# A change to a kernel

A Trainium2 kernel in raw Bass. Each change is traced through the code before it is run; then its result is given, and at the end why.

## The inputs

From the reference program:

~~~python
D_MODEL = 2048
BATCH = 1
SEQ = 512
DEPTH = 1
GLA_HEADS = 4
GLA_KEY_WIDTH = D_MODEL // 2
GLA_VAL_WIDTH = D_MODEL
GLA_DK = GLA_KEY_WIDTH // GLA_HEADS
GLA_DV = GLA_VAL_WIDTH // GLA_HEADS
GLA_GATE_RANK = 16
GLA_GATE_NORMALIZER = 16.0
GLA_CHUNK = 64
CONV_CHANNELS = D_MODEL
CONV_KERNEL = 31
PEER_HEADS = 8
PEER_N_KEYS = 128
PEER_N_EXPERTS = PEER_N_KEYS * PEER_N_KEYS
PEER_DKEY = 256
PEER_HALF = PEER_DKEY // 2
PEER_TOPK = 16
PEER_TOKEN_BLOCK = 128
EPS = 1e-6
IN_SIZES = (GLA_KEY_WIDTH, GLA_KEY_WIDTH, GLA_VAL_WIDTH, GLA_VAL_WIDTH,
            GLA_GATE_RANK, GLA_GATE_RANK, 2 * CONV_CHANNELS, D_MODEL, D_MODEL)
IN_WIDTH = 2 * GLA_KEY_WIDTH + 2 * GLA_VAL_WIDTH + 2 * GLA_GATE_RANK + 2 * CONV_CHANNELS + 2 * D_MODEL
kernel_name = "hybrid_gla_conformer_peer_encoder"
_drawn_inputs = setup_inputs
def setup_inputs(seed: int = 0) -> dict:
    key = jax.random.key(seed)
    ks = jax.random.split(key, 24)
    L, D = DEPTH, D_MODEL
    def nrm(k, shape, scale):
        return jax.random.normal(k, shape, jnp.float32) * scale
    return {
        "x": nrm(ks[0], (BATCH, SEQ, D), 1.0),
        "norm1_g": 1.0 + nrm(ks[1], (L, D), 0.02),
        "w_in": nrm(ks[2], (L, D, IN_WIDTH), D ** -0.5),
        "gla_gk_fwd_w": nrm(ks[3], (L, GLA_GATE_RANK, GLA_KEY_WIDTH), GLA_GATE_RANK ** -0.5),
        "gla_gk_fwd_b": nrm(ks[4], (L, GLA_KEY_WIDTH), 0.1),
        "gla_gk_bwd_w": nrm(ks[5], (L, GLA_GATE_RANK, GLA_KEY_WIDTH), GLA_GATE_RANK ** -0.5),
        "gla_gk_bwd_b": nrm(ks[6], (L, GLA_KEY_WIDTH), 0.1),
        "gla_onorm_g": 1.0 + nrm(ks[7], (L, GLA_HEADS, GLA_DV), 0.02),
        "gla_w_o": nrm(ks[8], (L, GLA_VAL_WIDTH, D), GLA_VAL_WIDTH ** -0.5),
        "conv_w": nrm(ks[9], (L, CONV_KERNEL, CONV_CHANNELS), CONV_KERNEL ** -0.5),
        "conv_b": nrm(ks[10], (L, CONV_CHANNELS), 0.01),
        "conv_ln_g": 1.0 + nrm(ks[11], (L, CONV_CHANNELS), 0.02),
        "conv_ln_b": nrm(ks[12], (L, CONV_CHANNELS), 0.01),
        "conv_w_pw2": nrm(ks[13], (L, CONV_CHANNELS, D), CONV_CHANNELS ** -0.5),
        "w_out": nrm(ks[14], (L, D, D), D ** -0.5),
        "norm2_g": 1.0 + nrm(ks[15], (L, D), 0.02),
        "peer_w_q": nrm(ks[16], (L, D, PEER_HEADS * PEER_DKEY), D ** -0.5),
        "peer_keys": nrm(ks[17], (L, PEER_HEADS, 2, PEER_N_KEYS, PEER_HALF), PEER_HALF ** -0.5),
        "peer_u": nrm(ks[18], (L, PEER_N_EXPERTS, D), D ** -0.5),
        "peer_v": nrm(ks[19], (L, PEER_N_EXPERTS, D), PEER_HEADS ** -0.5),
        "final_norm_g": 1.0 + nrm(ks[20], (D,), 0.02),
    }
def setup_inputs(seed=0):
    import zlib
    import numpy as np
    out = dict(_drawn_inputs(seed))
    spreads = {}
    factors = {'gla_gk_fwd_b': 3.084,
     'gla_gk_bwd_b': 3.06,
     'gla_onorm_g': 46.358,
     'conv_b': 4.042,
     'conv_ln_g': 40.974,
     'conv_ln_b': 80.518,
     'final_norm_g': 23.715,
     'norm2_g': 15.858}
    for name, (base, spread) in spreads.items():
        noise = np.random.default_rng([zlib.crc32(name.encode()), seed]).standard_normal(out[name].shape)
        drawn = base * np.exp(spread * noise) if base else spread * noise
        out[name] = __import__('jax').numpy.asarray(drawn.astype(out[name].dtype))
    for name, factor in factors.items():
        out[name] = (out[name] * factor).astype(out[name].dtype)
    return out
~~~

## The kernel

This version passes the check below. Parts that the changes do not touch are left out, as marked.

~~~python
import concourse.bass as bass
from concourse import mybir
from contextlib import ExitStack
import numpy as np
P = 128
F32 = mybir.dt.float32
U32 = mybir.dt.uint32
I32 = mybir.dt.int32
ALU = mybir.AluOpType
ACT = mybir.ActivationFunctionType
AX = mybir.AxisListType
D = 2048
T = 512
KT = D // P
NB = T // P
HEADS = 4
DK = 256
DV = 512
MT = DK // P
RANK = 16
TAPS = 31
PAD = TAPS // 2
EPS = 1e-6
PH = 8
# ... lines 25 to 40 left out
KEEP = P - PAD
TN = T1 - PAD
TILE = 2048
# ... lines 44 to 49 stand in the diff
SB_MB0 = SB_MA0 + 32
SB_OUT0 = SB_MB0 + 32
SB_WQ0 = SB_OUT0 + 16
# ... lines 53 to 69 left out
WHOLE = WHOLE_UNITS * TOP
# ... lines 71 to 120 left out
class Chain:
    def __init__(self, eng, sem):
        self.eng, self.sem, self.n = eng, sem, 0
    def enter(self):
        self.start = self.n
    def leave(self):
        self.wait()
        self.eng.sem_inc(self.sem, self.start - self.n)
# ... lines 129 to 137 left out
def hold(eng, sem, value, passed):
    eng.wait_ge(sem, value)
    eng.sem_inc(passed, 1)
def hybrid_block(nc, x, x_t, col_rows, w_in, w_v, w_ga, w_gb, w_gk, gk_f_w, gk_b_w, w_o, w_oq, w_pw2, w_pwq, w_out, norm2_g, w_q,
# ... lines 142 to 145 left out
    with ctx:
        def sb(name, shape, dt=F32):
            return ctx.enter_context(nc.sbuf_tensor(name, shape, dt))
        def sem(name):
            return ctx.enter_context(nc.semaphore(name))
        def view(t, off, *shape):
            n = 1
            for s in shape:
                n *= s
            a = t[:, off:off + n]
            if len(shape) == 2:
                a = a.rearrange("p (a b) -> p a b", b=shape[1])
            elif len(shape) == 3:
                a = a.rearrange("p (a b c) -> p a b c", b=shape[1], c=shape[2])
            return a
        arena_h = sb("arena_h", [P, KT * T])
        arena_o = sb("arena_o", [P, KT * T])
        YB = KT * T
        YB = KT * T
        RU, MG = YB, YB + 2 * SLOTS * D
        SG = MG + 4096
        arena_c = sb("arena_c", [P, SG + 1932])
        wring = sb("wring", [P, RING * TILE])
# ... lines 169 to 175 left out
        ones_d = gate_all[:, PH:2 * PH, :].rearrange("p u k -> p (u k)")
        hT = view(arena_h, 0, KT, T)
        h2T = view(arena_h, 0, KT, T)
        oT = view(arena_o, 0, KT, T)
        x2 = view(arena_o, 0, KT, T)
# ... lines 181 to 188 stand in the diff
            for d in shape:
                n *= d
            a = view(arena_c, o_[0], *shape)
            o_[0] += n
            return a
        qT = take(MT, T)
        kT = take(MT, T)
        v_tok = take(NB, DV)
# ... lines 197 to 199 left out
        pair_w = take(NB, T)
# ... lines 201 to 204 left out
        t_e = take(T)
        sq_o = take(NB, T)
        rstd_o = take(T)
        dec = take(4, 4)
        dif = take(4)
        later = take(P)
# ... lines 211 to 217 stand in the diff
        tmp0 = view(arena_c, RU + 4096, 512)
        mg0 = view(arena_c, RU + 6144, 4, 512)
        rstd0 = view(arena_c, RU + 1792, P)
# ... lines 221 to 312 left out
        def landed(n):
            if n < WHOLE:
                return uv_ready[n % SLOTS], 16 * (n // SLOTS + 1)
            s, turn = (n - WHOLE) % SLOTS2, (n - WHOLE) // SLOTS2 + 1
# ... lines 317 to 328 left out
        ps = [ctx.enter_context(nc.psum_tensor(f"bank{n}", [P, 512], F32)) for n in range(8)]
# ... lines 330 to 337 left out
        w_in_slot = [sem(f"w_slot{s}") for s in range(RING)]
        w_used = sem("w_used")
# ... lines 340 to 344 left out
        n1_mm = sem("n1_mm")
        n1_ms = sem("n1_ms")
        n1_root = sem("n1_root")
# ... lines 348 to 363 stand in the diff
        sc_done = sem("sc_done")
        o_mm = sem("o_mm")
        o_sum = sem("o_sum")
        o_ms = sem("o_ms")
        o_root = sem("o_root")
        o_added = sem("o_added")
        o_stat = sem("o_stat")
# ... lines 371 to 378 left out
        og0 = dict(mm=sem("og0_mm"), sig=sem("og0_sig"), used=sem("og0_used"))
        og1 = dict(mm=sem("og1_mm"), sig=sem("og1_sig"), used=sem("og1_used"))
        ln0, ln1 = ({what: sem(f"ln{n}_{what}")
# ... lines 382 to 389 left out
        out0 = dict(mm=sem("out0_mm"), free=sem("out0_free"))
        out1 = dict(mm=sem("out1_mm"), free=sem("out1_free"))
        out2 = dict(mm=sem("out2_mm"), free=sem("out2_free"))
# ... lines 393 to 436 left out
        def slot_all(n):
            return wring[:, (n % RING) * TILE:(n % RING + 1) * TILE]
        def w_tile(n):
# ... lines 440 to 445 stand in the diff
        def reach_flat(m, first, count):
            at = m * NB * NB + first
            return reach[:, at:at + count, :].rearrange("p b t -> p (b t)")
        @block.sync
        def _(sp):
            sp.dma_start(cols[:], col_rows).then_inc(cols_in, 16)
            sp.dma_start(wgk, w_gk).then_inc(wgk_in, 16)
            for c in range(4):
                sp.dma_start(hT[:, 4 * c:4 * c + 4, :], x_t[:, 4 * c:4 * c + 4, :]).then_inc(x_in[c], 16)
            def load(n, i, per, src):
                hold(sp, w_used, i * per + (n + 1), sp_passed)
                sp.dma_start(slot_all(n), src).then_inc(w_in_slot[n % RING], 16)
            def loads(n, i, per, w, at, count):
                for m in range(count):
                    load(n + m, i, per, piece(w, at + m))
# ... lines 461 to 467 stand in the diff
                    loads(first + 2, i, 4, w_val, i * 2 + o_val, 2)
            def row_loads(first, w, o):
                with sp.Fori(0, KT // 4) as i:
                    loads(first, i, 4, w, i * 4 + o, 4)
# ... lines 472 to 525 left out
        def _(pool):
            G = nc.gpsimd
            G.memset(ident[:], 0.0).then_inc(const_step, 1)
# ... lines 529 to 531 left out
            G.memset(ones_d, 1.0 / D).then_inc(consts, 1)
            G.memset(later, 1.0).then_inc(const_step, 1)
# ... lines 534 to 536 left out
            G.memset(reset, 1.0).then_inc(const_step, 1)
            pool.wait_ge(const_step, 3)
            G.memset(reset.rearrange("p (c t) -> p c t", t=P)[:, :, 0:1], 0.0).then_inc(consts, 1)
            G.iota(iota_i, pattern=[[1, TOP]], base=0, channel_multiplier=0).then_inc(const_step, 1)
            pool.wait_ge(const_step, 4)
            G.tensor_copy(iota16[:], iota_i).then_inc(consts, 1)
            for b in range(NB2):
                G.iota(row_base_i[:, b:b + 1], pattern=[[1, 1]], base=b * P * PITCH, channel_multiplier=PITCH)\
# ... lines 545 to 550 stand in the diff
                pool.wait_ge(idx_ready, U + 1)
                for k in range(TOP):
                    n = U * TOP + k
                    pool.wait_ge(row_used, n + 1)
# ... lines 555 to 572 left out
        def _(act):
            A = nc.scalar.activation
            for c in range(4):
                act.wait_ge(x_in[c], 16)
                for m in range(2):
                    two_of = slice(4 * c + 2 * m, 4 * c + 2 * m + 2)
                    A(sq_x[:, two_of, :], hT[:, two_of, :], ACT.Square).then_inc(n1_sq, 1)
            act.wait_ge(n1_ms, 1)
            A(rstd_x, rstd_x, ACT.Sqrt).then_inc(n1_root, 1)
# ... lines 582 to 591 stand in the diff
                    bias = cols[:, bass.ds(h * MT + (8 * (u // 2) + u % 2), 1), R_GK]
                    A(t_abs, ps[u][:], ACT.Abs, bias=bias).then_inc(z_exp, 1)
                    act.wait_ge(z_exp, h * 8 + (2 * u + 1))
                    A(t_abs, t_abs, ACT.Exp, scale=-1.0).then_inc(z_exp, 1)
                    act.wait_ge(z_exp, h * 8 + (2 * u + 2))
                    A(t_abs, t_abs, ACT.Ln, bias=1.0).then_inc(z_ln, 1)
                    act.wait_ge(z_dif, h * 4 + (u + 1))
                    A(t_e, t_d, ACT.Exp, scale=1.0 / 16 if fwd else -1.0 / 16).then_inc(z_dec, 1)
                    A(dec[:, u, 0:3], dif[:, 0:3], ACT.Exp, scale=1.0 / 16).then_inc(z_dec, 1)
# ... lines 601 to 609 stand in the diff
                for e in range(NB):
                    act.wait_ge(o_mm, h * 4 + (e + 1))
                    A(sq_o[:, e, :], ps[e][:], ACT.Square).then_inc(o_sum, 1)
                act.wait_ge(o_ms, h + 1)
                A(rstd_o, rstd_o, ACT.Sqrt).then_inc(o_root, 1)
            def two(bank, w):
# ... lines 616 to 624 left out
            act.dma_start(gbc2, norm2_g.broadcast_to([P, D])).then_inc(gbc_in, 16)
            act.dma_start(keysT, keys.rearrange("p (h n) -> p h n", n=NK)).then_inc(keys_in, 16)
            def og0_silu(n):
                act.wait_ge(og0["mm"], n + 1)
# ... lines 629 to 642 left out
            def ln_out(ln, t, lo, hi):
                A(cv[:, t, lo:hi], cv[:, t, lo:hi], ACT.Silu, bias=cols[:, t, R_LB:R_LB + 1],
                  scale=cols[:, t, R_LG:R_LG + 1]).then_inc(ln["act"], 1)
# ... lines 646 to 654 left out
            for g in range(4):
                act.wait_ge(mg0_tr, g + 1)
                A(mgT0[:, 4 * g:4 * g + 4, :], by_tile(ps[2 + g][:]), ACT.Copy).then_inc(mg0_ev, 1)
# ... lines 658 to 662 left out
            def norm2_out(b):
                for g in range(4):
# ... lines 665 to 667 left out
                    A(dst[:, 4 * g:4 * g + 4, :],
                      ps[n % 8][:].rearrange("p (k t) -> p k t", t=P), ACT.Copy).then_inc(n2_ev, 1)
            def queries_out(hg, m, nb, qh):
                for c in range(2):
                    act.wait_ge(pq_mm, hg * 2 + (c + 1))
                    A(qh[:, c, 0:nb * P], ps[4 * m + c][:, 0:nb * P], ACT.Copy).then_inc(pq_ev, 1)
            def scores_out(hg, m, nb, scores, scale=1.0):
                for c in range(2):
                    act.wait_ge(s_mm, hg * 2 + (c + 1))
                    A(scores(c), ps[4 * m + 2 + c][:, 0:nb * NK].rearrange("p (b n) -> p b n", n=NK),
                      ACT.Copy, scale=scale).then_inc(s_ev, 1)
# ... lines 679 to 684 left out
            def expert(U, k):
# ... lines 686 to 694 left out
                A(act_w[:, one], act_g[:, one], ACT.Copy, scale=gate_all[:, bass.ds(U, 1), k]).then_inc(w_ready, 1)
# ... lines 696 to 712 left out
            def first_taps(j):
                act.wait_ge(pair["glu1"]["use"], 2 * j + 4)
                for m in range(2):
                    t = 2 * j + m
                    A(cv[:, t, P:T], upad1[:, m, 0:T1], ACT.Identity, bias=cols[:, t, R_CB:R_CB + 1],
                      scale=cols[:, t, R_CW:R_CW + 1]).then_inc(tap1, 1)
            def og1_silu(j, s):
                for m in range(2):
                    act.wait_ge(og1["mm"], 4 * j + 2 * s + m + 1)
                    bank = ps[4 + 2 * s + m][:, 0:T1]
# ... lines 723 to 839 left out
            def gains_load():
                act.wait_ge(mix1_free, 1)
                act.dma_start(gbc_f, final_g.rearrange("(a d) -> a d", a=1).broadcast_to([P, D])).then_inc(gbc_in, 16)
            def dots_out(g):
# ... lines 844 to 847 left out
                for b in range(NB2):
                    A(dots_sb[:, m, b * 512:b * 512 + 512], ps[4 + 2 * m + b][:], ACT.Copy).then_inc(u_ev, 1)
# ... lines 850 to 852 left out
            for s in range(2, STEPS):
                if s >= len(EARLY):
                    expert(s // TOP, s % TOP)
                if s >= WHOLE:
# ... lines 857 to 860 left out
                    A(diag1[:, s % SLOTS, :], ident[:], ACT.Copy, scale=act_w[:, k:k + 1]).then_inc(diag1_ready, 1)
# ... lines 862 to 875 left out
            for q in (2, 3):
                part = slice(q * 512, (q + 1) * 512)
                A(y_last[:, part], y_last[:, part], ACT.Copy, scale=small[:, 63:64]).then_inc(fin_y_act, 1)
        @block.vector
        def _(dve):
# ... lines 881 to 886 left out
            for name, p in pair.items():
                dve.sem_inc(p["use"], 1 if name == "glu0" else 2)
            dve.sem_inc(og1["used"], 4)
            for o in (out0, out1):
                dve.sem_inc(o["free"], 2)
            dve.sem_inc(out2["free"], 4)
            dve.sem_inc(row_used, SLOTS)
            dve.sem_inc(u_ev, 4)
# ... lines 895 to 908 left out
            V.tensor_scalar(rstd_x, ps[0][:], EPS, None, ALU.add).then_inc(n1_ms, 1)
            dve.wait_ge(n1_root, 1)
            chain.step(V.reciprocal(rstd_x, rstd_x))
            for k in range(KT):
                if k % 4 == 0:
# ... lines 914 to 925 stand in the diff
                    dve.wait_ge(z_exp, h * 8 + (2 * u + 1))
                    chain.step(V.tensor_scalar(t_l, ps[u][:], bias, 0.0, ALU.add, ALU.min))
                    dve.wait_ge(z_ln, h * 4 + (u + 1))
                    chain.step(V.tensor_tensor(t_l, t_l, t_abs, ALU.subtract))
                    chain.step(V.tensor_tensor_scan(t_b, reset, t_l, 0.0, ALU.mult, ALU.add))
                    b3 = t_b.rearrange("p (c t) -> p c t", t=P)
                    src = b3
                    if d:
                        chain.step(V.tensor_tensor(t_l, t_b, t_l, ALU.subtract))
                        src = t_l.rearrange("p (c t) -> p c t", t=P)
                    ref = src[:, :, REF]
                    chain.mark(V.tensor_tensor(t_d.rearrange("p (c t) -> p c t", t=P), src,
                                               src[:, :, REF:REF + 1].broadcast_to([P, NB, P]), ALU.subtract))
                    chain.step(V.tensor_tensor(dif, b3[:, :, P - 1], ref, ALU.subtract))
# ... lines 940 to 946 stand in the diff
                        q_all = q_back[:, m, :].rearrange("p (c t) -> p c t", t=P)
                    chain.mark(V.tensor_tensor(q_all, qT[:, m, :].rearrange("p (c t) -> p c t", t=P),
                                               t_e.rearrange("p (c t) -> p c t", t=P), ALU.mult))
                    chain.wait()
                    V.tensor_tensor(km[:, d, m, :], kT[:, m, :], t_d, ALU.mult).then_inc(z_qk, 1)
                    for lag in (1, 2, 3):
# ... lines 953 to 960 left out
                            step = dec[:, u, lag - 1:3]
                        ins = V.tensor_tensor(far, near, step.unsqueeze(2).broadcast_to([P, n, P]), ALU.mult)
                        if lag < 3:
# ... lines 964 to 969 stand in the diff
                        .then_inc(sc_done, 1)
                for e in range(1, NB):
                    dve.wait_ge(o_sum, h * 4 + (e + 1))
                    ins = V.tensor_tensor(sq_o[:, 0, :], sq_o[:, 0, :], sq_o[:, e, :], ALU.add)
                    if e < NB - 1:
                        chain.step(ins)
# ... lines 976 to 982 stand in the diff
                    V.scalar_tensor_tensor(oT[:, bass.ds(h * 4 + e, 1), :].rearrange("p a t -> p (a t)"), ps[e][:],
                                           cols[:, bass.ds(h * 4 + e, 1), R_ON], rstd_o, ALU.mult, ALU.mult)\
                        .then_inc(ot_ev, 1)
                chain.leave()
            def by_two(bank, w):
                return ps[bank][:, 0:2 * w].rearrange("p (m t) -> p m t", t=w)
            dve.sem_inc(pair["glu0"]["use"], 1)
# ... lines 990 to 1019 left out
            def og0_scale(n):
                dve.wait_ge(og0["sig"], n + 1)
                dst = oT[:, 2 * n:2 * n + 2, 0:P]
                V.tensor_tensor(dst, by_two(n, P), dst, ALU.mult).then_inc(og0["used"], 1)
            def add_tiles(first):
# ... lines 1025 to 1027 left out
                V.tensor_tensor(sq0[:, 0, :], sq0[:, 0, :], sq0[:, 1, :], ALU.add).then_inc(ln0["added"], 1)
            def merge0(n):
# ... lines 1030 to 1035 left out
                if n >= 4:
                    V.tensor_tensor(mg0[:, n - 4, :], tmp0, mg0[:, n - 4, :], ALU.add).then_inc(mg0_done, 1)
# ... lines 1038 to 1050 left out
            V.tensor_scalar(rstd0, ps[1][:, 0:P], EPS, None, ALU.add).then_inc(ln0["ms"], 1)
# ... lines 1052 to 1061 left out
            for g in range(4):
                dve.wait_ge(out0["mm"], g + 1)
                dst = x2[:, 4 * g:4 * g + 4, 0:P]
                V.tensor_tensor(dst, by_tile(ps[g % 2][:]), dst, ALU.add).then_inc(out0["free"], 1)
# ... lines 1066 to 1069 left out
            def norm2_mean(b):
                dve.wait_ge(n2_sum, b + 1)
                mean_square(36 + b, 32 + b, D).then_inc(n2_ms, 1)
            def norm2(b, gain):
                dve.wait_ge(n2_root, b + 1)
                chain.step(inverse(44 + b, 40 + b))
                V.scalar_tensor_tensor(block_of(h2, b), block_of(x2, b), small[:, 44 + b:45 + b],
                                       gain, ALU.mult, ALU.mult).then_inc(n2_h, 1)
# ... lines 1078 to 1096 left out
            def topk_parts(first, count, nb, scores, w, place_in):
                vals, best, ee, es, idxf = w["vals"], w["best"], w["ee"], w["es"], w["idxf"]
                def halves(b):
# ... lines 1100 to 1235 left out
                    V.tensor_tensor(dst, val, sigm2, ALU.mult).then_inc(p["use"], 1)
                else:
                    chain.step(V.tensor_tensor(sigm2, val, sigm2, ALU.mult))
                    V.tensor_tensor(dst, sigm2, dst, ALU.add).then_inc(p["use"], 1)
# ... lines 1240 to 1338 left out
            def final_means(blocks):
                for b in blocks:
                    dve.wait_ge(fin_sum, b + 1)
                    mean_square(52 + b, 48 + b, D).then_inc(fin_ms, 1)
            def final_scale(blocks):
                for b in blocks:
# ... lines 1345 to 1348 left out
                    V.scalar_tensor_tensor(by_tile(y_ready[b]), block_of(x2, b), small[:, 60 + b:61 + b],
                                           by_tile(gbc_f), ALU.mult, ALU.mult).then_inc(fin_y, 1)
# ... lines 1351 to 1389 left out
            for q in (2, 3):
                V.scalar_tensor_tensor(by_tile(sum_last[:, (q - 2) * 512:(q - 1) * 512]), by_tile(v_part(end, q, 1)),
                                       act_w[:, TOP - 1:TOP], x2[:, 4 * q:4 * q + 4, (NB - 1) * P:NB * P],
                                       ALU.mult, ALU.add).then_inc(fin_last, 1)
# ... lines 1394 to 1398 left out
            def gain_of(q):
                part = slice(q * 512, (q + 1) * 512)
                dve.wait_ge(fin_part, q + 3)
                V.tensor_tensor(y_last[:, part], ps[q][:], gbc_f[:, part], ALU.mult).then_inc(fin_gain, 1)
# ... lines 1403 to 1405 left out
            mean_square(55, 51, D).then_inc(fin_ms, 1)
# ... lines 1407 to 1411 left out
            V.tensor_scalar(y_last[:, 0:D // 2], y_last[:, 0:D // 2], small[:, 63:64], None, ALU.mult).then_inc(fin_y, 1)
        @block.tensor
        def _(pe):
            M = nc.tensor.matmul
# ... lines 1416 to 1421 left out
                    last.then_inc(done, 1)
            def tile_ready(n, i=None, per=0):
                if i is None:
# ... lines 1425 to 1431 stand in the diff
                return M(ps[0][:], ones_d, sq_x[:, (0, 4, 8, 12, 14)[n], :], start=n == 0, stop=n == 4)
            def gate_ranks(c):
                pe.wait_ge(x_in[c], 16)
                for k in range(4 * c, 4 * c + 4):
                    last = M(ps[6][0:32 + RANK, :], wgk[:, k, :], hT[:, k, :], start=k == 0, stop=k == KT - 1)
                last.then_inc(glow_mm, 1)
            pe.wait_ge(wgk_gain, 1)
            gate_ranks(0)
            gate_ranks(1)
            for n in range(4):
                square_sum(n)
# ... lines 1443 to 1445 left out
            def project(slot, act_in, bank, lo=0, hi=T, at=0, normed=None):
                for k in range(KT):
                    if normed:
                        pe.wait_ge(normed, k + 1)
                    last = M(ps[bank][:, at:at + hi - lo], w_tile(slot)[:, k, :], act_in[:, k, lo:hi],
                             start=k == 0, stop=k == KT - 1)
                    if k == 0:
                        last.then_inc(w_used, 1)
                return last
            def scores(h, j):
                def part(bank, lo, hi, d, moving):
                    for m in range(MT):
                        last = M(ps[bank][:, lo:hi], km[:, d, m, j * P:j * P + P], moving(m),
                                 start=m == 0, stop=m == MT - 1)
                    return last
# ... lines 1461 to 1500 stand in the diff
                    scores(h, j)
                for e in range(NB):
                    for j in range(NB):
                        if e == 0:
                            pe.wait_ge(sc_done, h * 4 + (j + 1))
                        last = M(ps[e][:], v_tok[:, j, e * P:e * P + P], pair_w[:, j, :],
                                 start=j == 0, stop=j == NB - 1)
                    last.then_inc(o_mm, 1)
# ... lines 1509 to 1514 left out
            def pairs(name, first, val_in, lo, hi, base=0):
                p = pair[name]
                with pe.Fori(0, KT // 4) as i:
                    for m in range(2):
                        pe.wait_ge(p["use"], i * 2 + (base + m + 1))
                        two_tiles(first + 4 * m, i, 8, hT, 4 + 2 * m, lo, hi).then_inc(p["gate"], 1)
                        two_tiles(first + 4 * m + 2, i, 8, val_in, 5 + 2 * m, lo, hi).then_inc(p["val"], 1)
            pairs("glu0", SB_GLU0, hT, 0, GL)
            for n in range(8):
                if n == 4:
                    pe.wait_ge(pair["glu0"]["use"], 2 + 8)
                two_tiles(SB_OG0 + 2 * n, None, 0, hT, n, 0, P).then_inc(og0["mm"], 1)
            pe.wait_ge(og0["used"], 1)
            pe.wait_ge(ln0["added"], 1)
            M(ps[0][:, 0:P], ones_d, sq0[:, 0, :], start=True, stop=True).then_inc(ln0["sum"], 1)
            def columns(first, i, per, tokens, bank):
                for s in range(4):
                    tile_ready(first + s, i, per)
                    for k in range(QUART):
                        kk = s * QUART + k
                        last = M(ps[bank][:], tokens[:, kk, 0:P], w_quart(s)[:, k, :],
                                 start=kk == 0, stop=kk == KT - 1)
                        if k == 0:
                            last.then_inc(w_used, 1)
                return last
            def groups0(first, val_in, base):
                p = pair["m0"]
                for n in range(4):
                    m = n % 2
                    pe.wait_ge(p["use"], base + n + 1)
                    columns(first + 8 * n, None, 0, hT, 4 + 2 * m).then_inc(p["gate"], 1)
                    columns(first + 8 * n + 4, None, 0, val_in, 5 + 2 * m).then_inc(p["val"], 1)
                    if base + n == 0:
                        pe.wait_ge(ln0["added"], 2)
                        M(ps[1][:, 0:P], ones_d, sq0[:, 0, :], start=True, stop=True).then_inc(ln0["sum"], 1)
# ... lines 1550 to 1560 left out
            def project_out(i, first, lhs, nb, bank0, out, ready=None):
                for g in range(2):
                    for s in range(4):
# ... lines 1564 to 1566 left out
                        for k in range(QUART):
                            kk = s * QUART + k
                            for b in range(nb):
# ... lines 1570 to 1573 left out
                                if k == 0 and b == 0:
                                    last.then_inc(w_used, 1)
                                if kk == KT - 1:
                                    last.then_inc(out["mm"], 1)
# ... lines 1578 to 1596 left out
            def out0_group(g):
                for s in range(4):
# ... lines 1599 to 1601 left out
                    for k in range(QUART):
                        kk = s * QUART + k
# ... lines 1604 to 1723 left out
            def dot_group(first, i, per, m, count):
                pe.wait_ge(u_ev, count)
                for t in range(2):
                    tile_ready(first + t, i, per)
                    for k in range(QUART):
                        kk = t * QUART + k
# ... lines 1730 to 1752 left out
            def sums(n):
# ... lines 1754 to 1763 left out
            for s in range(WHOLE, STEPS):
# ... lines 1765 to 1774 left out
                if 0 <= first < 2 * KT:
                    for step in range(first, first + QUERY_STEP):
                        c, kk = step // KT, step % KT
# ... lines 1778 to 1823 left out
def kernel(**inputs):
# ... lines 1825 to 1831 left out
    for name in _INS:
        a = np.ascontiguousarray(inputs[name])
        arrays["in_" + name] = a
        args.append(nc.dram_tensor("in_" + name, a.shape, mb.dt.from_np(a.dtype), kind="ExternalInput").ap())
# ... lines 1836 to 1843 left out
~~~

## The check

Each version is built for the chip and then run in the instruction-level simulator with its race detector on. The run must end, and the outputs must be finite and agree with the reference within bounds. A version can fail by a data race, a semaphore race, a deadlock, NaN or inf, wrong values, a read of memory that it has not written, or a refusal by the build. The simulator fills memory that was never written with NaN and refuses most reads of bytes that still belong to an earlier tile. The race detector takes semaphore waits and drains, with what follows from them, as order. Queue order serves between TensorE's matmuls and transposes, except in the row-tile case below; on another engine it does not order a compute instruction's write after an earlier compute instruction's read, whatever the distance. It also counts as data races, when nothing orders them, two engines on one PSUM bank and 32-partition quadrant, reads included; two matmuls from different row tiles of one tiling mode into one bank and quadrant; and two Pool instructions in which different Q7 cores both read or both write the same 16 partitions, the cores being counted from each operand's start partition. A wait on an engine's compute instruction covers its earlier compute instructions. Most reads of SBUF or PSUM bytes last written under another tensor's name are refused, padding included.

## Change 1, to the kernel above

~~~diff
--- before.py
+++ after.py
@@ -44,6 +44,12 @@
 RING = 4
 QUART = KT // 4
 HEAD_TILES = 8
+HALF_TILE = TILE // 2
+(P1, P2, P5, P6, P3, P7, P4) = range(7)
+(E1, E5) = (1, 2)
+(U2, C11, C12_PART, C12, U3, C22, C21) = range(1, 8)
+PRODUCTS, COPIES, ADDS = 21, 6, 21
+SUMS = 16
 SB_GLU0 = HEADS * HEAD_TILES
 SB_OG0 = SB_GLU0 + 32
 SB_MA0 = SB_OG0 + 16
@@ -181,8 +187,6 @@
         cv = view(arena_c, 0, KT, T)
         h2 = view(arena_c, 0, KT, T)
         sq_x = view(arena_c, 0, KT, T)
-        rstd_x = view(arena_c, SG, T)
-        wgk = view(arena_c, SG + T, KT, 32 + RANK)
         o_ = [0]
         def take(*shape):
             n = 1
@@ -211,7 +215,16 @@
         reset = take(T)
         gkw = take(DK)
         glow = take(T)
-        assert o_[0] <= SG, o_[0]
+        h_1, h_2, h_3, h_4 = (take(KT // 2, T // 2) for _ in range(4))
+        q_s4, k_s1 = take(HALF_TILE), take(HALF_TILE)
+        assert o_[0] <= SG + 1932, o_[0]
+        q_s1, q_s2 = (view(arena_o, (KT - 4) * T + n * HALF_TILE, HALF_TILE) for n in range(2))
+        pair_flat = pair_w.rearrange("p j t -> p (j t)")
+        k_s2, k_s4 = (pair_flat[:, n * HALF_TILE:(n + 1) * HALF_TILE] for n in range(2))
+        sum_sets = ((q_s1, q_s2, q_s4), (k_s1, k_s2, k_s4))
+        sq_flat = sq_o.rearrange("p e t -> p (e t)")
+        rstd_x = sq_flat[:, 0:T]
+        wgk = sq_flat[:, T:T + KT * (32 + RANK)].rearrange("p (k r) -> p k r", r=32 + RANK)
         sig0 = view(arena_c, RU, 2, 2, GL)
         upad0 = view(arena_c, RU + 600, 2, P + 2 * PAD)
         sigm0 = view(arena_c, RU + 1024, 2, 512)
@@ -348,16 +361,16 @@
         n1_done = sem("n1_done")
         glow_mm = sem("glow_mm")
         glow_done = sem("glow_done")
-        q_mm = sem("q_mm")
-        q_ev = sem("q_ev")
+        mm = sem("mm")
+        copied = sem("copied")
         z_mm = sem("z_mm")
         z_exp = sem("z_exp")
         z_ln = sem("z_ln")
         z_dif = sem("z_dif")
         z_dec = sem("z_dec")
         z_qk = sem("z_qk")
-        v_mm = sem("v_mm")
-        v_ev = sem("v_ev")
+        w_sum = sem("w_sum")
+        summed = sem("summed")
         z_reach = sem("z_reach")
         sc_mm = sem("sc_mm")
         sc_ev = sem("sc_ev")
@@ -440,6 +453,25 @@
             return view(wring, (n % RING) * TILE, KT, P)
         def w_quart(n):
             return view(wring, (n % RING) * TILE, QUART, 512)
+        def token_half(t):
+            return slice(t * (T // 2), (t + 1) * (T // 2))
+        def quarter_of(which, j, t):
+            if which == 2:
+                return v_tok[:, 2 * t:2 * t + 2, j * (DV // 2):(j + 1) * (DV // 2)]
+            return (qT, kT)[which][:, j, token_half(t)]
+        def in_bank(which, bank):
+            if which == 2:
+                return ps[bank][:].rearrange("p (b c) -> p b c", c=DV // 2)
+            return ps[bank][:, 0:T // 2]
+        SCALES = (DK ** -0.5, 1.0, 1.0)
+        def bank_of(which, product):
+            return 4 + (7 * which + product + 3) % 4
+        def product_count(h, which, product):
+            return h * PRODUCTS + (7 * which + product + 1)
+        def weight_half(slot, first):
+            return wring[:, slot * TILE + first * HALF_TILE:slot * TILE + (first + 1) * HALF_TILE]
+        def weight_cols(slot, j):
+            return w_quart(slot)[:, :, j * (DV // 2):(j + 1) * (DV // 2)]
         def reached(m, first, count):
             at = m * NB * NB + first
             return reach[:, at:at + (count - 1) * (NB + 1) + 1:NB + 1, :]
@@ -461,7 +493,8 @@
             with sp.Fori(0, HEADS) as h:
                 loads(0, h, HEAD_TILES, w_in, h * 2 + WQ, 2)
                 loads(2, h, HEAD_TILES, w_in, h * 2 + WK, 2)
-                loads(4, h, HEAD_TILES, w_v, h * 4, 4)
+                for n, quart in enumerate((0, 2, 1, 3)):
+                    loads(4 + n, h, HEAD_TILES, w_v, h * 4 + quart, 1)
             def pair_loads(first, w_gate, o_gate, w_val, o_val):
                 with sp.Fori(0, KT // 2) as i:
                     loads(first, i, 4, w_gate, i * 2 + o_gate, 2)
@@ -545,6 +578,38 @@
                     .then_inc(const_step, 1)
             pool.wait_ge(const_step, 6)
             G.tensor_copy(row_base, row_base_i).then_inc(consts, 1)
+            def weight_sums(n, set_of, a11, a12, a21, a22):
+                s1, s2, s4 = set_of
+                G.tensor_tensor(s1, a21, a22, ALU.add).then_inc(w_sum, 1)
+                pool.wait_ge(w_sum, n + 1)
+                G.tensor_tensor(s2, s1, a11, ALU.subtract).then_inc(w_sum, 1)
+                pool.wait_ge(w_sum, n + 2)
+                G.tensor_tensor(s4, a12, s2, ALU.subtract).then_inc(w_sum, 1)
+                G.tensor_tensor(a21, a11, a21, ALU.subtract).then_inc(w_sum, 1)
+            def by_cols(a):
+                return a.rearrange("p (k c) -> p k c", c=DV // 2)
+            for h in range(HEADS):
+                turn = 2 * h + 1
+                for which in range(2):
+                    slot = 2 * which
+                    pool.wait_ge(w_in_slot[slot], 16 * turn)
+                    pool.wait_ge(w_in_slot[slot + 1], 16 * turn)
+                    if h:
+                        if which == 0:
+                            pool.wait_ge(mm, product_count(h - 1, 2, P3))
+                        else:
+                            pool.wait_ge(o_mm, h * 4)
+                    weight_sums(h * SUMS + 4 * which, sum_sets[which],
+                                weight_half(slot, 0), weight_half(slot, 1),
+                                weight_half(slot + 1, 0), weight_half(slot + 1, 1))
+                for chunk in range(2):
+                    slot = 2 * chunk
+                    pool.wait_ge(w_in_slot[slot], 16 * (turn + 1))
+                    pool.wait_ge(w_in_slot[slot + 1], 16 * (turn + 1))
+                    pool.wait_ge(mm, product_count(h, chunk, P3))
+                    weight_sums(h * SUMS + 8 + 4 * chunk, [by_cols(a) for a in sum_sets[chunk]],
+                                weight_cols(slot, 0), weight_cols(slot + 1, 0),
+                                weight_cols(slot, 1), weight_cols(slot + 1, 1))
             def column(idx, m, k):
                 return bass.IndirectOffsetOnAxis(ap=idx[:, m, k:k + 1], axis=0)
             for U in range(WHOLE_UNITS):
@@ -582,10 +647,13 @@
             with act.Fori(0, HEADS) as h:
                 act.dma_start(gkw[0:RANK, :], gk_f_w[0][:, bass.ds(h * DK, DK)]).then_inc(gkw_in, 16)
                 act.dma_start(gkw[32:32 + RANK, :], gk_b_w[0][:, bass.ds(h * DK, DK)]).then_inc(gkw_in, 16)
-                for n in range(4):
-                    act.wait_ge(q_mm, h * 4 + (n + 1))
-                    dst = qT[:, n, :] if n < 2 else kT[:, n - 2, :]
-                    A(dst, ps[4 + n][:], ACT.Copy, scale=DK ** -0.5 if n < 2 else 1.0).then_inc(q_ev, 1)
+                def copy_out(which, product, j, t):
+                    act.wait_ge(mm, product_count(h, which, product))
+                    A(quarter_of(which, j, t), in_bank(which, bank_of(which, product)), ACT.Copy, scale=SCALES[which])\
+                        .then_inc(copied, 1)
+                for which in range(2):
+                    copy_out(which, P1, 0, 0)
+                    copy_out(which, P5, 1, 1)
                 for u in range(4):
                     fwd = u < 2
                     act.wait_ge(z_mm, h * 4 + (u + 1))
@@ -601,9 +669,9 @@
                     act.wait_ge(z_dec, h * 12 + (3 * u + 2))
                     A(t_d, t_d, ACT.Exp, scale=-1.0 / 16 if fwd else 1.0 / 16).then_inc(z_dec, 1)
                     act.wait_ge(z_qk, h * 4 + (u + 1))
-                for b in range(NB):
-                    act.wait_ge(v_mm, h * 4 + (b + 1))
-                    A(v_tok[:, b, :], ps[4 + b][:], ACT.Copy).then_inc(v_ev, 1)
+                    if u == 2:
+                        copy_out(2, P1, 0, 0)
+                copy_out(2, P5, 1, 1)
                 for j in range(NB):
                     act.wait_ge(sc_mm, h * 4 + (j + 1))
                     A(pair_w[:, j, :], ps[j][:], ACT.Copy).then_inc(sc_ev, 1)
@@ -914,12 +982,41 @@
                     dve.wait_ge(glow_mm, k // 4 + 1)
                 V.scalar_tensor_tensor(hT[:, k, :], hT[:, k, :], cols[:, k, R_N1:R_N1 + 1], rstd_x,
                                        ALU.mult, ALU.mult).then_inc(n1_done, 1)
+            lower, upper = hT[:, 0:KT // 2, :], hT[:, KT // 2:KT, :]
+            dve.wait_ge(n1_done, KT)
+            V.tensor_tensor(h_1, lower[:, :, token_half(1)], lower[:, :, token_half(0)], ALU.subtract).then_inc(n1_done, 1)
+            dve.wait_ge(n1_done, KT + 1)
+            V.tensor_tensor(h_2, upper[:, :, token_half(1)], h_1, ALU.subtract).then_inc(n1_done, 1)
+            V.tensor_tensor(h_3, upper[:, :, token_half(1)], lower[:, :, token_half(1)], ALU.subtract).then_inc(n1_done, 1)
+            dve.wait_ge(n1_done, KT + 3)
+            V.tensor_tensor(h_4, upper[:, :, token_half(0)], h_2, ALU.subtract).then_inc(n1_done, 1)
             for d in range(2):
                 rank = slice(32 * d, 32 * d + RANK)
                 V.tensor_tensor(glow[rank, :], ps[6][rank, :], rstd_x[rank, :], ALU.mult).then_inc(glow_done, 1)
             dve.wait_ge(consts, 6)
             with dve.Fori(0, HEADS) as h:
                 chain.enter()
+                def add_product(which, n, product, other, to):
+                    dve.wait_ge(mm, product_count(h, which, product))
+                    V.scalar_tensor_tensor(quarter_of(which, *to), in_bank(which, bank_of(which, product)), SCALES[which],
+                                           quarter_of(which, *other), ALU.mult, ALU.add).then_inc(summed, 1)
+                    dve.wait_ge(summed, h * ADDS + (7 * which + n))
+                def add_quarter(which, n, other, to, source):
+                    V.tensor_tensor(quarter_of(which, *to), quarter_of(which, *source), quarter_of(which, *other), ALU.add)\
+                        .then_inc(summed, 1)
+                    dve.wait_ge(summed, h * ADDS + (7 * which + n))
+                def add_out(which):
+                    dve.wait_ge(copied, h * COPIES + (2 * which + E1))
+                    add_product(which, U2, P6, (0, 0), (1, 0))
+                    add_product(which, C11, P2, (0, 0), (0, 0))
+                    dve.wait_ge(copied, h * COPIES + (2 * which + E5))
+                    add_quarter(which, C12_PART, (1, 0), (0, 1), (1, 1))
+                    add_product(which, C12, P3, (0, 1), (0, 1))
+                    add_product(which, U3, P7, (1, 0), (1, 0))
+                    add_quarter(which, C22, (1, 0), (1, 1), (1, 1))
+                    add_product(which, C21, P4, (1, 0), (1, 0))
+                add_out(0)
+                add_out(1)
                 for u in range(4):
                     d, m = u // 2, u % 2
                     bias = cols[:, bass.ds(h * MT + (8 * d + m), 1), R_GK]
@@ -940,7 +1037,6 @@
                     chain.step(V.tensor_tensor(dif[:, 0:3], dif[:, 0:3], src[:, 1:4, REF], ALU.add))
                     V.tensor_scalar(t_d, t_d, CLAMP, -CLAMP, ALU.min, ALU.max).then_inc(z_dif, 1)
                     dve.wait_ge(z_dec, h * 12 + (3 * u + 3))
-                    dve.wait_ge(q_ev, h * 4 + 4)
                     if d == 0:
                         q_all = reached(m, 0, NB)
                     else:
@@ -964,6 +1060,7 @@
                             chain.step(ins)
                         else:
                             ins.then_inc(z_reach, 1)
+                add_out(2)
                 for j in range(NB):
                     hold(dve, sc_ev, h * 4 + (j + 1), dve_passed)
                     V.copy_predicated(pair_w[:, j, j * P:j * P + P], later.bitcast(U32), ps[4 + j][:, 0:P])\
@@ -976,7 +1073,7 @@
                     else:
                         ins.then_inc(o_added, 1)
                 dve.wait_ge(o_stat, h + 1)
-                V.tensor_scalar(rstd_o, ps[7][:], float(D) / DV, EPS, ALU.mult, ALU.add).then_inc(o_ms, 1)
+                V.tensor_scalar(rstd_o, ps[6][:], float(D) / DV, EPS, ALU.mult, ALU.add).then_inc(o_ms, 1)
                 dve.wait_ge(o_root, h + 1)
                 chain.step(V.reciprocal(rstd_o, rstd_o))
                 for e in range(NB):
@@ -1425,7 +1522,7 @@
                     pe.wait_ge(w_in_slot[n % RING], 16 * (n // RING + 1))
                 else:
                     pe.wait_ge(w_in_slot[n % RING], i * (16 // RING * per) + 16 * (n // RING + 1))
-            pe.sem_inc(w_used, RING - 1)
+            pe.sem_inc(w_used, RING)
             pe.wait_ge(consts, 2)
             def square_sum(n):
                 pe.wait_ge(n1_sum, n + 1)
@@ -1461,40 +1558,103 @@
                 part(j, j * P, T, 0, lambda m: reach_flat(m, NB * j + j, NB - j))
                 if j:
                     part(j, 0, j * P, 1, lambda m: reach_flat(m, NB * j, j))
-                pe.wait_ge(v_ev, h * 4 + (j + 1))
+                pe.wait_ge(summed, h * ADDS + (14 + (U2, C12, U3, C21)[j]))
                 part(4 + j, 0, P, 1, lambda m: q_back[:, m, j * P:j * P + P]).then_inc(sc_mm, 1)
             def heads_sum(h):
                 pe.wait_ge(o_added, h + 1)
-                M(ps[7][:], ones_d, sq_o[:, 0, :], start=True, stop=True).then_inc(o_stat, 1)
+                M(ps[6][:], ones_d, sq_o[:, 0, :], start=True, stop=True).then_inc(o_stat, 1)
+            halves = hT[:, 0:KT // 2, :], hT[:, KT // 2:KT, :]
+            def seven(which, waits, weights, sums, product):
+                first = []
+                for n, (w, tokens) in enumerate((
+                        (weights[0], halves[0][:, :, token_half(0)]), (weights[1], halves[1][:, :, token_half(0)]),
+                        (sums[0], h_1), (sums[1], h_2), (sums[2], halves[1][:, :, token_half(1)]),
+                        (weights[2], h_3), (weights[3], h_4))):
+                    waits(n)
+                    first.append(product(w, tokens, bank_of(which, n), n))
+                return first
             for h in range(HEADS):
-                for n in range(2 * MT):
-                    tile_ready(n, h, HEAD_TILES)
-                    if h == 0 and n == 2:
-                        pe.wait_ge(glow_done, 2)
-                    if h and n == 3:
+                def half_product(weights, act_in, bank, n, normed=False):
+                    for k in range(KT // 2):
+                        if normed and n < 2:
+                            pe.wait_ge(n1_done, n * (KT // 2) + k + 1)
+                        last = M(ps[bank][:, 0:T // 2], weights[:, k * P:(k + 1) * P], act_in[:, k, :],
+                                 start=k == 0, stop=k == KT // 2 - 1)
+                        if k == 0:
+                            first = last
+                    last.then_inc(mm, 1)
+                    return first
+                def v_product(weights, act_in, bank, n):
+                    for b in range(2):
+                        for k in range(KT // 2):
+                            if n >= 2 and b == 0 and k % QUART == 0 and n != P4:
+                                pe.wait_ge(w_sum, h * SUMS + (8 + k + (n - 1)))
+                            last = M(ps[bank][:, b * (DV // 2):(b + 1) * (DV // 2)], act_in[:, k, b * P:b * P + P],
+                                     weights[k // QUART][:, k % QUART, :], start=k == 0, stop=k == KT // 2 - 1)
+                            if b == 1 and k == QUART:
+                                second = last
+                    last.then_inc(mm, 1)
+                    return second
+                def copied_by(which, n):
+                    pe.wait_ge(copied, h * COPIES + (2 * which + n))
+                def added_by(which, n):
+                    pe.wait_ge(summed, h * ADDS + (7 * which + n))
+                def columns_wait(which, n):
+                    if n in (P1, P4):
+                        tile_ready(2 * which + n // P4, h, HEAD_TILES)
+                    elif n != P2:
+                        pe.wait_ge(w_sum, h * SUMS + (4 * which + n - 1))
+                    if h == 0 and n >= 2 and n != P3:
+                        pe.wait_ge(n1_done, KT + (1, 2, 0, 3, 4)[n - 2])
+                    if n == P3:
+                        copied_by(which, E1)
+                    if n == P7:
+                        added_by(which, C11)
+                    if n == P4:
+                        copied_by(which, E5)
+                def q_wait(n):
+                    columns_wait(0, n)
+                    if h and n == P2:
+                        heads_sum(h - 1)
+                    if h and n == P6:
                         pe.wait_ge(o_ms, h)
-                    project(n, hT, 4 + n, normed=n1_done if h + n == 0 else None).then_inc(q_mm, 1)
-                    if h and n == 0:
-                        heads_sum(h - 1)
+                def k_wait(n):
+                    columns_wait(1, n)
+                    if n < 4:
+                        added_by(0, (U2, C12, U3, C21)[n])
+                def v_wait(n):
+                    if n < 4:
+                        added_by(1, (U2, C12, U3, C21)[n])
+                    if n == P3:
+                        copied_by(2, E1)
+                    if n == P7:
+                        added_by(2, C11)
+                    if n == P4:
+                        copied_by(2, E5)
+                first = seven(0, q_wait, (weight_half(0, 0), weight_half(0, 1), weight_half(1, 0), weight_half(1, 1)),
+                              sum_sets[0], lambda *to: half_product(*to, normed=h == 0))
+                if h:
+                    first[P1].then_inc(w_used, 1)
+                first[P4].then_inc(w_used, 1)
+                first = seven(1, k_wait, (weight_half(2, 0), weight_half(2, 1), weight_half(3, 0), weight_half(3, 1)),
+                              sum_sets[1], half_product)
+                first[P4].then_inc(w_used, 2)
                 pe.wait_ge(gkw_in, h * 32 + 32)
+                pe.wait_ge(glow_done, 2)
                 if h:
                     pe.wait_ge(ot_ev, h * 4)
                 for u in range(4):
                     rank = slice(32 * (u // 2), 32 * (u // 2) + RANK)
                     M(ps[u][:], gkw[rank, (u % 2) * P:(u % 2) * P + P], glow[rank, :],
                       start=True, stop=True).then_inc(z_mm, 1)
-                pe.wait_ge(q_ev, h * 4 + 4)
-                for s in range(4):
-                    tile_ready(4 + s, h, HEAD_TILES)
-                    for k in range(QUART):
-                        kk = s * QUART + k
-                        for b in range(NB):
-                            last = M(ps[4 + b][:], hT[:, kk, b * P:b * P + P], w_quart(s)[:, k, :],
-                                     start=kk == 0, stop=kk == KT - 1)
-                            if k == 0 and b == 0:
-                                last.then_inc(w_used, 1)
-                            if kk == KT - 1:
-                                last.then_inc(v_mm, 1)
+                for n in range(4):
+                    tile_ready(4 + n, h, HEAD_TILES)
+                first = seven(2, v_wait, [[weight_cols(n, j), weight_cols(n + 2, j)] for n, j in
+                                          ((0, 0), (1, 0), (0, 1), (1, 1))],
+                              [[sum_sets[n][i].rearrange("p (k c) -> p k c", c=DV // 2) for n in range(2)]
+                               for i in range(3)], v_product)
+                first[P1].then_inc(w_used, 1)
+                first[P4].then_inc(w_used, 3)
                 pe.wait_ge(z_qk, h * 4 + 4)
                 pe.wait_ge(z_reach, h * 4 + 4)
                 for j in range(NB):
~~~

### Trace

1. Hunks in order.
 - Constants: product order P1=0, P2=1, P5=2, P6=3, P3=4, P7=5, P4=6; add order U2=1 to C21=7; 21 products, 6 copies, 21 adds and 16 sums per head.
 - `rstd_x` and `wgk` move into `sq_o`.
 - `h_1`..`h_4`, `q_s4` and `k_s1` are taken from `arena_c`; `q_s1` and `q_s2` lie in `arena_o`; `k_s2` and `k_s4` lie in `pair_w`.
 - Semaphores `mm`, `copied`, `w_sum` and `summed` replace `q_mm`, `q_ev`, `v_mm` and `v_ev`.
 - Helpers for banks 4 to 7 and for ring halves.
 - SP loads the v quarters in the order 0, 2, 1, 3.
 - Pool builds the weight sums.
 - ACT copies P1 and P5 out of PSUM.
 - DVE builds `h_1`..`h_4` and does the adds; the `rstd_o` source moves to bank 6.
 - PE: `w_used` starts at RING; q, k and v become seven products each, with new `w_used` increments.

2. Size and place of the moved names. `sq_o` is 4*512 = 2048 columns. `rstd_x` takes 512 and `wgk` takes 16*48 = 768, so 1280 fit. Both finish their work in the prologue, before ACT writes `sq_o` at the end of head 0. The arena has an assert against SG+1932; the sum cannot be formed because lines 197 to 199 and 201 to 204 are left out. `q_s1` and `q_s2` cover 2*1024 columns from tile 12, which are tiles 12 to 15 of `oT`, first written as `oT` in head 3 after its products. No fault shows here.

3. Algebra for one operand. Pool makes s1=a21+a22, s2=s1-a11, s4=a12-s2 and a21:=a11-a21. DVE makes h_1=b12-b11, h_2=b22-h_1, h_3=b22-b12 and h_4=b21-h_2. The products are a11·b11, a12·b21, s1·h_1, s2·h_2, s4·b22, (a11-a21)·h_3 and a22·h_4. Winograd's sums follow: U2=P1+P6, C11=P1+P2, U3=U2+P7, C22=U3+P5, C12=U2+P5+P3, C21=U3+P4 with that sign of h_4 (b21-h_2). The adds match these. The values hold.

4. Pool inside one set. Does `a21` get overwritten while s1's instruction still reads it? `pool.wait_ge(w_sum, n + 1)` stands between them. s2 waits for s1, and s4 waits for n+2. PE waits in `columns_wait`: P5 needs 1, P6 needs 2, P3 needs 3, P7 needs 4. P7 is thus behind the in-place write. The operands are fp32 in SBUF, legal for GpSimd. This closes.

5. Banks. `bank_of` gives (7*which+product+3)%4 + 4. For q: P1 in 7, P2 in 4, P5 in 5, P6 in 6, P3 in 7, P7 in 4, P4 in 5. P3 into 7 waits for copy E1; P7 into 4 waits for C11; P4 into 5 waits for copy E5. For k: P1 in 6 waits for U2 of q, P2 in 7 for C12, P5 in 4 for U3, P6 in 5 for C21. Each bank's reader is covered before its next writer. Bank 6 for `heads_sum` is issued before q's P2 of the next head, and P6 into bank 6 waits on `o_ms`. This closes.

6. The ring. SP's `load` does `hold(sp, w_used, i * per + (n + 1), sp_passed)`, so in head 0 load n needs `w_used` >= n+1. PE begins with `pe.sem_inc(w_used, RING)`, giving 4, so loads 0 to 3 go into slots 0 to 3.
 - q in head 0: `if h:` skips the P1 increment, and `first[P4].then_inc(w_used, 1)` gives 5. Load 4 (needs 5) goes to slot 0. By then P7 of q has waited for all four Pool sums, so slot 0 has no readers left.
 - k in head 0: `first[P4].then_inc(w_used, 2)` gives 7. Loads 5 and 6 (need 6 and 7) go to slots 1 and 2.
 - Load 7 needs 8, and goes to slot 3, still read by k's P4 while the count is 7.

7. Who supplies the eighth count? The printed increments after k are `first[P1].then_inc(w_used, 1)` and `first[P4].then_inc(w_used, 3)` of v. The first hangs on `second`, the matmul at b=1, k=QUART of v's P1. The gate matmuls between k and v raise only `z_mm`. So the eighth count needs v's P1 to run.

8. What must PE pass before v's P1? The code is `for n in range(4): tile_ready(4 + n, h, HEAD_TILES)`, ahead of `seven(2, ...)`. For n=3 and h=0 it waits `w_in_slot[3]` >= 0*(16 // 4 * 8) + 16*(7 // 4 + 1) = 32. That is the second landing in slot 3, which is load 7. v's P1 itself reads only `weight_cols(0, 0)` and `weight_cols(2, 0)`, but the wait covers slots 1 and 3 as well.

9. Is this a true cycle? SP stands at `wait_ge(w_used, 8)` with the count at 7, and load 7 is not issued. PE stands at `wait_ge(w_in_slot[3], 32)` with the count at 16. PE's queue is in order, so no v matmul can pass. No printed instruction on Pool, ACT or DVE raises `w_used`; Pool too waits for `w_in_slot[3]` at 32 in its chunk 1.

10. Could a hidden `w_used` increment exist in lines 1416 to 1421 or 1443 to 1445? In the old kernel load 4 needs 5 with a start of 3, which comes from the first matmul of tile 1, and that first matmul is what shows tile 0 finished. One extra count would have released slot 0 while tile 0 was read, a race the passing kernel cannot have. The totals agree: old 3+32 = 35, new 4+7+3*8 = 35. Nothing hidden is needed.

11. Does an earlier head-0 step fail first? The DVE sums wait for `n1_done` KT, KT+1 and KT+3. q's P5, P6, P7 and P4 wait for KT+1, +2, +3 and +4, and P3 needs only the `hT` tiles already covered. The copies wait on `mm`, and U2 waits on `copied`. Pool's head-0 write of `k_s2` and `k_s4` into `pair_w` has no wait on readers of `sq_x`, which is arena columns 0 to 8191. qT, kT and v_tok fill 4096 columns and lines 197 to 199 are left out, so an overlap is not shown. The waits on `gkw_in` (32) and `glow_done` (2) do not depend on the ring.

12. Weighing. The cycle of steps 6 to 9 is met in head 0 on every schedule: tile 7 cannot be fetched before v's P1, and v's P1 cannot start before tile 7 has landed. The `pair_w` question is only a possibility on unseen offsets. The forecast is a hang in the first head, with SP short by one count on `w_used` and PE held on slot 3.

Verdict before the run: it deadlocks (chance of passing: 3 in 100).

### Result

The version failed with a data race.

~~~text
PsumBankConflict: PSUM bank conflict (core 0): DVE READ(bank6) and the earlier PE WRITE(bank6) both use PSUM bank 6, partitions 0-31, and nothing orders them: the earlier instruction is PE instruction #53 and engine DVE is only synchronized with PE instructions through #21.
Prior Instruction I-15915 :  PE Matmult out=[dt.float32@bank6_set:[[512, 128], [1, 256]]] in=[dt.float32@arena_c_set+23700:[[30604, 128], [1, 256]], dt.float32@arena_o_set+8064:[[8192, 128], [1, 128]]] start_tensor_calc=False stop_tensor_calc=True tile_size=(128, 128) tile_position=(0, 0)  update:S[mm]++1
Current Instruction I-8813 : DVE TensorTensor out=[dt.float32@arena_c_set+19348:[[30604, 16], [1, 512]]] in=[dt.float32@bank6_set:[[512, 16], [1, 512]], dt.float32@arena_c_set+15872:[[30604, 16], [1, 512]]] op=AluOpType.mult  update:S[glow_done]++1
~~~

## Trying a fix

The message names the DVE multiply that raises `glow_done`, reading bank 6, and an earlier PE matmul into bank 6. That matmul reads `h_2` at `arena_c` 21908 + 7*256 = 23700, so it is the last of q's P6: `bank_of(0, P6)` is 4 + 6 % 4 = 6. The change dropped the wait on `glow_done` before the third tile and put one only after k. Nothing orders `glow`'s two reads before P6, so the wait belongs there, in head 0.

Behind it stands the ring cycle of steps 6 to 9: load 7 needs `w_used` 8, which v's P1 supplies, yet PE first waits for tile 7. P1 reads slots 0 and 2 and P2 slots 1 and 3, so each product should wait for its own two tiles.

~~~diff
--- before.py
+++ after.py
@@ -1617,4 +1617,6 @@
                     if h and n == P2:
                         heads_sum(h - 1)
+                    if h == 0 and n == P6:
+                        pe.wait_ge(glow_done, 2)
                     if h and n == P6:
                         pe.wait_ge(o_ms, h)
@@ -1624,4 +1626,7 @@
                         added_by(0, (U2, C12, U3, C21)[n])
                 def v_wait(n):
+                    if n < P5:
+                        tile_ready(4 + n, h, HEAD_TILES)
+                        tile_ready(6 + n, h, HEAD_TILES)
                     if n < 4:
                         added_by(1, (U2, C12, U3, C21)[n])
@@ -1648,6 +1653,4 @@
                     M(ps[u][:], gkw[rank, (u % 2) * P:(u % 2) * P + P], glow[rank, :],
                       start=True, stop=True).then_inc(z_mm, 1)
-                for n in range(4):
-                    tile_ready(4 + n, h, HEAD_TILES)
                 first = seven(2, v_wait, [[weight_cols(n, j), weight_cols(n + 2, j)] for n, j in
                                           ((0, 0), (1, 0), (0, 1), (1, 1))],
~~~

P6 now follows both `glow` reads, which depend on no product, so that wait closes no cycle. Tiles 4 and 6 land with `w_used` at 7; v's P1 raises it to 8, and on PE only P2 waits for tiles 5 and 7. P5, P6, P3 and P7 stay behind Pool's sums, and P4 reuses P2's tiles. The `w_used` totals are unchanged. What remains is a fault in left-out lines or a semaphore order that the first failure hid; neither is visible in the printed code. Chance of passing: 81 in 100.

The patched version passed the check.

The pass confirms that the race on bank 6 is gone and that the kernel runs through; it was not run on a chip. The patch cures the race. The wait for two tiles a product was not run alone, so the hang is unproven by a run. The later wait on `glow_done` now adds no order.

## Why change 1 failed

One rule decides the reported race. Two engines on one PSUM bank and quadrant need an order, whatever the columns; before the change, the wait under `if h == 0 and n == 2` stood before the first projection into bank 6. A second rule bears on the hang, which no run reported: the count that lets a slot be refilled must not depend on work behind the wait for that slot. Before the change, each tile's first matmul gave it.

A chip would be harmed. By the code, P6 can overwrite the ranks before they are read. By the Trainium skill's page "PSUM — Partial Sum Buffer", an overlapping access of two engines to one bank and quadrant raises an error and can give wrong data.

The trace in hindsight. Step 5 went wrong. It says "Each bank's reader is covered before its next writer", but it checked only readers among the products and the head sum. The prologue's reader of bank 6 was left out, and the `o_ms` wait it cites is under `if h and n == P6`, so it is absent in head 0. Step 1 did not list the moved `glow_done` wait. Step 11 named that wait only as independent of the ring. The removed lines and `ps[6][rank, :]` showed the gap before the run.

The ring count of steps 6 to 10 stands on recount. The hang follows from the printed lines, but no run showed it: the race is reported earlier, and the patched version, which lets P1 start on tiles 4 and 6, mends both at once. Step 12 ranked the hang first, though the bank 6 race comes earlier.

To carry over. When a change moves a wait and renumbers PSUM banks, list for each bank the last prologue reader as well as the loop's readers. Then find the wait that holds back the first trip's writer, setting aside waits under `if h`.
